# A change to a kernel

A Trainium2 kernel in raw Bass. Each change is traced through the code before it is run; then its result is given, and at the end why.

## The inputs

From the reference program:

~~~python
D_MODEL = 1024
BATCH = 1
SEQ = 256
DEPTH = 1
DEC_BATCH = 8
DEC_SEQ = 4
PAST_LEN = 256
PAGE_SIZE = 128
HEAD_DIM = 64
H_A = 8
HKV_A = 1
G_A = H_A // HKV_A
H_IDX = 8
D_IDX = 64
TOPK_A_MAX = 256
H_B = 8
HKV_B = 2
G_B = H_B // HKV_B
MOBA_BLOCK = 256
TOPK_B = 3
D_FF = 2752
ROPE_THETA = 10000.0
EPS = 1e-6
Q_BLOCK = 128
W_QA = H_A * HEAD_DIM
W_KA = HKV_A * HEAD_DIM
W_VA = HKV_A * HEAD_DIM
W_QI = H_IDX * D_IDX
W_KI = D_IDX
W_WI = H_IDX
W_QB = H_B * HEAD_DIM
W_KB = HKV_B * HEAD_DIM
W_VB = HKV_B * HEAD_DIM
N_IN = W_QA + W_KA + W_VA + W_QI + W_KI + W_WI + W_QB + W_KB + W_VB + 2 * D_MODEL
kernel_name = "hybrid_dsa_moba_macaron_step"
_drawn_inputs = setup_inputs
def setup_inputs(seed: int = 0) -> dict:
    key = jax.random.key(seed)
    ks = jax.random.split(key, 32)
    n_pages = PAST_LEN // PAGE_SIZE
    n_used = DEC_BATCH * n_pages
    n_pool = n_used + n_used // 4
    def nrm(k, shape, scale=1.0):
        return jax.random.normal(k, shape, jnp.float32) * scale
    def gain(k, shape):
        return 1.0 + 0.01 * jax.random.normal(k, shape, jnp.float32)
    page_table = jax.random.permutation(ks[7], n_pool)[:n_used].reshape(DEC_BATCH, n_pages).astype(jnp.int32)
    return {
        "x_prompt": nrm(ks[0], (BATCH, SEQ, D_MODEL)),
        "x_sample": nrm(ks[1], (DEC_BATCH, DEC_SEQ, D_MODEL)),
        "cache_k_a": nrm(ks[2], (DEPTH, n_pool, PAGE_SIZE, HKV_A, HEAD_DIM)),
        "cache_v_a": nrm(ks[3], (DEPTH, n_pool, PAGE_SIZE, HKV_A, HEAD_DIM)),
        "cache_kidx_a": nrm(ks[4], (DEPTH, n_pool, PAGE_SIZE, D_IDX)),
        "cache_k_b": nrm(ks[5], (DEPTH, n_pool, PAGE_SIZE, HKV_B, HEAD_DIM)),
        "cache_v_b": nrm(ks[6], (DEPTH, n_pool, PAGE_SIZE, HKV_B, HEAD_DIM)),
        "page_table": page_table,
        "ffn1_norm": gain(ks[8], (DEPTH, D_MODEL)),
        "ffn1_w_in": nrm(ks[9], (DEPTH, D_MODEL, 2 * D_FF), D_MODEL ** -0.5),
        "ffn1_w_out": nrm(ks[10], (DEPTH, D_FF, D_MODEL), D_FF ** -0.5),
        "mix_norm": gain(ks[11], (DEPTH, D_MODEL)),
        "w_in": nrm(ks[12], (DEPTH, D_MODEL, N_IN), D_MODEL ** -0.5),
        "q_norm_a": gain(ks[13], (DEPTH, HEAD_DIM)),
        "k_norm_a": gain(ks[14], (DEPTH, HEAD_DIM)),
        "q_norm_b": gain(ks[15], (DEPTH, HEAD_DIM)),
        "k_norm_b": gain(ks[16], (DEPTH, HEAD_DIM)),
        "gate_bias": nrm(ks[17], (DEPTH, 2 * D_MODEL), 0.01),
        "w_up_a": nrm(ks[18], (DEPTH, H_A * HEAD_DIM, D_MODEL), (H_A * HEAD_DIM) ** -0.5),
        "w_up_b": nrm(ks[19], (DEPTH, H_B * HEAD_DIM, D_MODEL), (H_B * HEAD_DIM) ** -0.5),
        "w_out": nrm(ks[20], (DEPTH, D_MODEL, D_MODEL), D_MODEL ** -0.5),
        "ffn2_norm": gain(ks[21], (DEPTH, D_MODEL)),
        "ffn2_w_in": nrm(ks[22], (DEPTH, D_MODEL, 2 * D_FF), D_MODEL ** -0.5),
        "ffn2_w_out": nrm(ks[23], (DEPTH, D_FF, D_MODEL), D_FF ** -0.5),
    }
def setup_inputs(seed=0):
    import zlib
    import numpy as np
    out = dict(_drawn_inputs(seed))
    spreads = {}
    factors = {'ffn1_norm': 7.722,
     'mix_norm': 4.898,
     'q_norm_a': 52.953,
     'k_norm_a': 32.371,
     'q_norm_b': 56.998,
     'k_norm_b': 22.032,
     'gate_bias': 64.0,
     'ffn2_norm': 42.088}
    for name, (base, spread) in spreads.items():
        noise = np.random.default_rng([zlib.crc32(name.encode()), seed]).standard_normal(out[name].shape)
        drawn = base * np.exp(spread * noise) if base else spread * noise
        out[name] = __import__('jax').numpy.asarray(drawn.astype(out[name].dtype))
    for name, factor in factors.items():
        out[name] = (out[name] * factor).astype(out[name].dtype)
    return out
~~~

## The kernel

This version passes the check below. Parts that the changes do not touch are left out, as marked.

~~~python
from contextlib import ExitStack
import numpy as np
import concourse.bass as bass
from concourse import mybir
F32 = mybir.dt.float32
F32R = mybir.dt.float32r
BF16 = mybir.dt.bfloat16
I32 = mybir.dt.int32
ALU = mybir.AluOpType
ACT = mybir.ActivationFunctionType
AX = mybir.AxisListType.X
P = 128
EPS = 1e-6
ROPE_THETA = 10000.0
NEG = -float(2.0 ** 100)
TAKEN = -3.0e38
TAKEN_LIMIT = -2.0e38
NP_TOK, N_SEQ, N_NEW = 256, 8, 4
NS_TOK = N_SEQ * N_NEW
N = NP_TOK + NS_TOK
PAST = 256
PAGE = 128
NPG = PAST // PAGE
HD = 64
HEADS = 8
TOPK_PROMPT = NP_TOK // 4
TOPK_SAMPLE = (PAST + N_NEW) // 4
NK_S = PAST + NS_TOK
D = 1024
KB = D // P
DFF = 2752
FB = -(-DFF // P)
FTAIL = DFF - (FB - 1) * P
NR, NU = 6, 4
AHEAD = NU
C_ID, C_SWAP, C_BLK, C_ONE = 0, P, 2 * P, 3 * P
C_COS, C_SIN = 4 * P, 4 * P + N
C_CAUSAL = C_SIN + N
C_MASKS = C_CAUSAL + 2 * P
C_EXP = C_MASKS + NK_S
C_EXPT = C_EXP + 2 * P
C_HSEL = C_EXPT + 2 * NS_TOK
C_ALL = C_HSEL + HEADS
def shape_constants():
    c = np.zeros((P, C_ALL), np.float32)
    half = HD // 2
    inv = (np.float32(ROPE_THETA) ** (-np.arange(half, dtype=np.float32) / np.float32(half))).astype(np.float32)
    pos = np.concatenate([np.arange(NP_TOK), np.tile(PAST + np.arange(N_NEW), N_SEQ)]).astype(np.float32)
    ang = (pos[None, :] * inv[:, None]).astype(np.float32)
    c[:, C_COS:C_COS + N] = np.tile(np.cos(ang), (4, 1))
    c[:, C_SIN:C_SIN + N] = np.tile(np.concatenate([-np.sin(ang), np.sin(ang)]), (2, 1))
# ... lines 52 to 68 left out
def weight_plan():
    units, first = [], {}
# ... lines 71 to 93 left out
    qa, ka, va = 0, wq, wq + wk
    qi = va + wk
    ki = qi + wq
    wi = ki + wk
    qb = wi + HEADS
    kb_ = qb + wq
    vb = kb_ + 2 * HD
    ga = vb + 2 * HD
    def project(*cols):
        units.append((KB, sum(w for w, _ in cols), [(0, P, 0, KB, sum(w for w, _ in cols[:i]), w, "w_in", 0, at)
                                                    for i, (w, at) in enumerate(cols)]))
    for m in range(4):
        project((P, qi + m * P))
    project((HD, ka), (HD, ka))
    project((HD, ki), (HD, ki))
    project((P, kb_))
    project((P, vb))
    project((HD, va), (HEADS, wi))
    for m in range(4):
        project((HD, qb + m * HD), (HD, qb + (m + 4) * HD))
    for m in range(4):
        project((P, qa + m * P))
    for m in range(16):
        project((P, ga + m * P))
# ... lines 118 to 125 left out
    return units, first
def packed_weights(weights):
    units, _ = weight_plan()
    out = np.zeros((len(units), P, KB, P), np.float32)
    for v, (_, _, pieces) in enumerate(units):
        for p0, np_, k0, nk, c0, w, name, r0, s0 in pieces:
            piece = weights[name][r0:r0 + nk * np_, s0:s0 + w].reshape(nk, np_, w)
            out[v, p0:p0 + np_, k0:k0 + nk, c0:c0 + w] = piece.transpose(1, 0, 2)
    return out
U_QI, U_KA, U_KI, U_KB, U_VB, U_VW, U_QB, U_QA, U_GATE, U_END = 0, 4, 5, 6, 7, 8, 9, 13, 17, 33
NORMED = [U_KA, U_KB] + list(range(U_QB, U_QA + 4))
LAST_QUERY = {U_KB: 0, U_QB + 3: 1, U_QA + 3: 2}
ROTATED = [u for u in range(U_GATE) if u not in (U_VB, U_VW)]
GAIN_OF = {U_KA: 41, U_KB: 43} | {u: 42 for u in range(U_QB, U_QB + 4)} | {u: 40 for u in range(U_QA, U_QA + 4)}
GAIN_ROWS = 44
T_VB, T_VA, T_WI, T_ALL = 0, 2 * HD, 3 * HD, 3 * HD + HEADS
X_PARTS = ((0, 2), (2, 4), (4, KB))
WARM = 16
Y_PARTS = ((0, 4), (4, 6), (6, 7), (7, KB))
IDX, MOBA, DSA = 0, 1, 2
N_STEPS = 24
STEPS_OF_SLOT = {12 + i: [2 * i, 2 * i + 1] for i in range(4)} | {17 + 2 * i: [8 + 2 * i, 9 + 2 * i] for i in range(8)}
TOK_SLOT, SCORE_SLOT = 11, 16
ROT_DELAY = 3
SEARCH_SLOT, SEARCH_STEPS = 20, 3
def step_kind(m):
    kind, a = divmod(m, 8)
    return (kind, 1, a) if a < 4 else (kind, 0, a - 4) if a < 6 else (kind, 2, a - 6)
def step_heads(form, i):
    return (i % 2, [i - i % 2, i - i % 2 + 1], 2 * P) if form == 1 else (i, [0, 1, 2, 3], P)
def out_group(m):
    kind, form, i = step_kind(m)
    g = (kind - 1) * 3 + {1: 0, 0: 1, 2: 2}[form]
    return g, i == {1: 3, 0: 1, 2: 1}[form]
def build(nc, a, o):
    units, first = weight_plan()
    ctx = ExitStack()
    with ctx:
        sems = {}
        def sem(name):
            sems[name] = ctx.enter_context(nc.semaphore(name))
            return sems[name]
        here = [-(-nc.sbuf_base // 128) * 128]
        def sb(name, shape, dt=F32, at=None):
            size = int(np.prod(shape[1:])) * (2 if dt == BF16 else 4)
            where = here[0] if at is None else at
            t = nc.alloc_sbuf_tensor_at(name, shape, dt, offset=where)
            if at is None:
                here[0] += -(-size // 32) * 32
            return t, where
        def new(name, shape, dt=F32):
            return sb(name, shape, dt)[0]
# ... lines 178 to 188 left out
        qi, _ = sb("qi", [P, 4, N], at=blk(0))
# ... lines 190 to 196 left out
        kv, _ = sb("kv", [P, 5, N], at=blk(36))
        roots, _ = sb("roots", [P, 2, N], at=blk(41))
# ... lines 199 to 202 left out
        mhi, _ = sb("mhi", [P, KB, N], F32R, at=blk(36))
        mlo, _ = sb("mlo", [P, KB, N], F32R, at=at_kt)
# ... lines 205 to 209 left out
        gains = new("gains", [P, GAIN_ROWS])
# ... lines 211 to 230 left out
        nmax = new("nmax", [P, 4 * N_STEPS])
        rsum = new("rsum", [P, 4 * N_STEPS])
        rinv = new("rinv", [P, 4 * N_STEPS])
        wi_p = new("wi_p", [P, 2, HEADS])
        wsel = new("wsel", [P, 2, HEADS])
        wcol = new("wcol", [P, 2])
        wexp = new("wexp", [P, 2, NS_TOK])
        assert here[0] <= nc.sbuf_usable_end, (here, nc.sbuf_usable_end)
        ps = [ctx.enter_context(nc.psum_tensor(f"ps{i}", [P, 512], F32)) for i in range(8)]
        zloc = ([qi[:, i, :] for i in range(4)] + [kv[:, i, :] for i in range(5)]
                + [qb[:, i, :] for i in range(4)] + [qa[:, i, :] for i in range(4)])
        KT_OF = {IDX: 0, MOBA: 1, DSA: 2}
        Q_OF = {IDX: qi, MOBA: qb, DSA: qa}
        K_OF = {IDX: kv[:, 1, :], MOBA: kv[:, 2, :], DSA: kv[:, 0, :]}
        c_ = lambda at, n, rows_=P: cst[0:rows_, at:at + n]
        raw_in = [sem(f"raw_in{i}") for i in range(NR)]
        (first_in, second_in, consts_in, gains_in, ptab_in, pages_in, out_done) = [sem(s) for s in
            "first_in second_in consts_in gains_in ptab_in pages_in out_done".split()]
        x_in = [sem(f"x_in{i}") for i in range(len(X_PARTS))]
# ... lines 250 to 252 left out
        w_hi, w_lo, unit_done = [sem(s) for s in "w_hi w_lo unit_done".split()]
        first_hi, first_lo, x_squared = [sem(s) for s in "first_hi first_lo x_squared".split()]
        (gate_scaled, silu_done, pair_free, prod_ready, h_hi, h_lo, down_evac) = [sem(s) for s in
            "gate_scaled silu_done pair_free prod_ready h_hi h_lo down_evac".split()]
        (z_ready, zsq_ready, zg_ready, zms_done, zroot_ready, zrstd_ready, zn_ready) = [sem(s) for s in
            "z_ready zsq_ready zg_ready zms_done zroot_ready zrstd_ready zn_ready".split()]
        swapped, rot_ready, rot_cos, z_final = [sem(s) for s in "swapped rot_ready rot_cos z_final".split()]
        (tok_T, tok_ready, va2_ready, wi_ready, wexp_ps, wexp_ready) = [sem(s) for s in
            "tok_T tok_ready va2_ready wi_ready wexp_ps wexp_ready".split()]
        qz_zero, qz_ready = [sem(s) for s in "qz_zero qz_ready".split()]
        (logits_done, max_done, soft_done, rinv_ready, probs_ready, probsT_done, probsT_ready) = [sem(s) for s in
            "logits_done max_done soft_done rinv_ready probs_ready probsT_done probsT_ready".split()]
        pv_done, out_hi, out_lo = [sem(s) for s in "pv_done out_hi out_lo".split()]
        idx_acc, score_ps, score_ready, sel_ready = [sem(s) for s in "idx_acc score_ps score_ready sel_ready".split()]
        (up_b_done, sig_ready, a_gated, b_gated, m_scaled, m_hi, m_lo, o_evac) = [sem(s) for s in
            "up_b_done sig_ready a_gated b_gated m_scaled m_hi m_lo o_evac".split()]
        dve_chain, pool_chain = [sem(s) for s in "dve_chain pool_chain".split()]
        LOOP_UNITS, LOOP_PAIRS = 12, 6
        G_LOOPS = FB // 2 // 3
        G_HEAD = 2
        D_LOOPS = D // P // 4
        FIRST_HALF = KB // 2
        PAGE_DMAS = 16 * 7 * N_SEQ * NPG
        MS_AFTER = (2, 1)
        SQUARES = (KB // 2, KB // 2 + 1, KB // 2 + 2)
        MS_BANK = (7, 0, 7)
        BANKS_FREE = 3
        DOWN_FREE = 3
        UP_A_BANK = (0, 1, 4, 5)
        UP_B_BANK = (7, 6, 2, 3)
        def landed(v):
            return 16 * (v // NR + 1)
        LANDED_A_TURN = 16 * (LOOP_UNITS // NR)
        def x_part(k):
            return next(i for i, (a_, b_) in enumerate(X_PARTS) if a_ <= k < b_)
        def index_among(u, those):
            return those.index(u)
        def sample_columns(ap, kind, s):
            order = "p (b s m t) -> p s m b t" if kind == MOBA else "p (b m s t) -> p s m b t"
            return ap.rearrange(order, b=N_SEQ, m=4, s=2, t=N_NEW)[:, s]
        def z_bank(u):
            return (6, 7, 1, 2)[u] if u < 4 else 6 + u % 2
        def last_of_bank(u):
            return u - 2 if u >= 6 else u - 4
        def out_views(t, bank, kind, form):
            if form < 2:
                return [(t[:, :, form * P:(form + 1) * P], bank[:, :].rearrange("p (m q) -> p m q", m=4))]
            halves = [slice(s * HD, (s + 1) * HD) for s in range(2)]
            return [(t[h, :, NP_TOK:N].rearrange("p m (b t) -> p m b t", t=N_NEW),
                     sample_columns(bank[h, 0:2 * P], kind, s)) for s, h in enumerate(halves)]
        block = ctx.enter_context(nc.Block())
        @block.sync
        def _(sp):
            def load_x(i):
                k0, k1 = X_PARTS[i]
                sp.dma_start(x[:, k0:k1, :], a["x"][:, k0:k1, :]).then_inc(x_in[i], 16)
            def load(v, it=None):
                at = 0 if it is None else LOOP_UNITS * it
                if v >= NR:
                    sp.wait_ge(w_hi, v - NR + 1 + at)
                    sp.wait_ge(w_lo, v - NR + 1 + at)
                nk = units[v][0]
                src = a["weights"][v] if it is None else a["weights"][bass.ds(v + at, 1)].rearrange("u p k c -> (u p) k c")
                if v == 0:
                    half = slice(0, FIRST_HALF)
                    sp.dma_start(raw[:, 0, half, :], src[:, half, :]).then_inc(first_in, 16)
                    load_x(0)
                    load_x(1)
                    sp.dma_start(raw[:, 1, half, :], a["weights"][1][:, half, :]).then_inc(second_in, 16)
                    half = slice(FIRST_HALF, KB)
                    sp.dma_start(raw[:, 0, half, :], src[:, half, :]).then_inc(raw_in[0], 16)
                    load_x(2)
                elif v == 1:
                    half = slice(FIRST_HALF, KB)
                    sp.dma_start(raw[:, 1, half, :], src[:, half, :]).then_inc(raw_in[1], 16)
                else:
                    sp.dma_start(raw[:, v % NR, 0:nk, :], src[:, 0:nk, :]).then_inc(raw_in[v % NR], 16)
            for f in (1, 2):
                g0, d0 = first[f"G{f}"], first[f"D{f}"]
# ... lines 332 to 335 left out
                        load(v, it)
                for v in range(g0 + G_LOOPS * LOOP_UNITS, d0):
                    load(v)
                with sp.Fori(0, D_LOOPS) as it:
                    for v in range(d0, d0 + LOOP_UNITS):
                        load(v, it)
                if f == 1:
                    for v in range(first["P"], first["G2"]):
                        load(v)
            for k0, k1 in Y_PARTS:
                sp.wait_ge(down_evac, DOWN_FREE + KB + k1)
                sp.dma_start(o["y"][:, k0:k1, :], x[:, k0:k1, :]).then_inc(out_done, 16)
            sp.wait_ge(out_done, 16 * (5 + len(Y_PARTS)))
        @block.gpsimd
        def _(pool):
            pool_ops = [0]
            def squares(r, ready, base):
                n = pool_ops[0]
                for k in range(KB + 1):
                    if k < KB:
# ... lines 356 to 358 left out
                        dst = sq_block[k % 2] if k else ssq
                        nc.gpsimd.tensor_tensor(dst, x[:, k, :], x[:, k, :], ALU.mult).then_inc(pool_chain, 1)
                    if k >= 2:
                        pool.wait_ge(pool_chain, n + 2 * k - 2)
# ... lines 363 to 365 left out
            for k in range(0, KB, 2):
                pool.wait_ge(x_squared, k + 2)
                nc.gpsimd.tensor_tensor(sq[:, k, :], sq[:, k, :], sq[:, k + 1, :], ALU.add).then_inc(squares_ready, 1)
            nc.gpsimd.dma_start(ptab[:], a["page_table"].rearrange("a b -> (a b)")[None, :]).then_inc(ptab_in, 16)
            pool.wait_ge(ptab_in, 16)
            n_pool = a["cache_v_a"].shape[0]
# ... lines 372 to 381 left out
            def sample_queries(kind):
                if kind == IDX:
                    nc.gpsimd.memset(qz[:], 0.0).then_inc(qz_zero, 1)
                    pool.wait_ge(qz_zero, 1)
                for s in range(2):
                    half = slice(s * HD, (s + 1) * HD)
                    dst = sample_columns(qz[half, kind, :], kind, s)
                    src = Q_OF[kind][half, :, NP_TOK:N].rearrange("p m (b t) -> p m b t", t=N_NEW)
                    nc.gpsimd.tensor_copy(dst, src).then_inc(qz_ready, 1)
                    pool.wait_ge(qz_ready, 2 * kind + s + 1)
            def weigh(m):
                kind, form, i = step_kind(m)
                nh, w = {1: (2, 2 * P), 0: (4, P), 2: (1, NK_S)}[form]
                pool.wait_ge(rinv_ready, m - 7)
                pool.wait_ge(soft_done, m + 1)
                pv = probs[:, m % 2, 0:nh * w].rearrange("p (h k) -> p h k", h=nh)
                r = rinv[:, 4 * m:4 * m + nh].unsqueeze(2).to_broadcast([P, nh, w])
                nc.gpsimd.tensor_tensor(pv, pv, r, ALU.mult).then_inc(probs_ready, 1)
            for u in range(U_END):
                if u - 1 != NORMED[-1]:
# ... lines 402 to 404 left out
                if u - ROT_DELAY in ROTATED:
                    i = index_among(u - ROT_DELAY, ROTATED)
                    z = zloc[u - ROT_DELAY]
                    pool.wait_ge(swapped, i + 1)
                    nc.gpsimd.tensor_tensor(z, z, c_(C_COS, N), ALU.mult).then_inc(rot_cos, 1)
                    pool.wait_ge(rot_cos, i + 1)
                    pool.wait_ge(rot_ready, i + 1)
                    nc.gpsimd.tensor_tensor(z, z, rot_tmp[:, i % 2, :], ALU.add).then_inc(z_final, 1)
                    if u - ROT_DELAY in LAST_QUERY:
                        pool.wait_ge(z_final, i + 1)
                        sample_queries(LAST_QUERY[u - ROT_DELAY])
                if u - 1 == NORMED[-1]:
                    for m in STEPS_OF_SLOT.get(u, []):
                        weigh(m)
                if u - 1 in NORMED:
                    i = index_among(u - 1, NORMED)
                    pool.wait_ge(zg_ready, i + 1)
                    pool.wait_ge(zrstd_ready, i + 1)
                    nc.gpsimd.tensor_tensor(zloc[u - 1], zloc[u - 1], roots[:, i % 2, :], ALU.mult).then_inc(zn_ready, 1)
                if u == TOK_SLOT:
                    pool.wait_ge(tok_ready, 3)
                    for s in range(2):
                        nc.gpsimd.tensor_copy(va2[:, s * HD:(s + 1) * HD], tok[0:NS_TOK, 2, T_VA:T_WI]).then_inc(va2_ready, 1)
                        pool.wait_ge(va2_ready, s + 1)
            squares(2, o_evac, 0)
        @block.scalar
        def _(act):
            act.dma_start(gains[:], a["gain_cols"]).then_inc(gains_in, 16)
            def split_hi(v, it=0):
                nk, w, _ = units[v]
                act.wait_ge(raw_in[v % NR], landed(v) + LANDED_A_TURN * it)
                if v >= NU:
                    act.wait_ge(unit_done, v - NU + 1 + LOOP_UNITS * it)
                nc.scalar.activation(whi[:, v % NU, 0:nk, 0:w], raw[:, v % NR, 0:nk, 0:w], ACT.Copy)\
                    .then_inc(w_hi, 1)
            def first_split_hi(v, half):
                act.wait_ge(raw_in[v] if half else (first_in, second_in)[v], 16)
                ks = slice(half * FIRST_HALF, (half + 1) * FIRST_HALF)
                nc.scalar.activation(whi[:, v, ks, :], raw[:, v, ks, :], ACT.Copy).then_inc(w_hi if half else first_hi, 1)
            def square(k):
                nc.scalar.activation(sq[:, k, :], x[:, k, :], ACT.Square).then_inc(x_squared, 1)
            preloads = [0]
            act.wait_ge(masks_ready, 1)
            def preload(function):
                c = 5 + preloads[0]
                preloads[0] += 1
                nc.scalar.activation(eps_col[:, c:c + 1], eps_col[:, 0:1], function)
            def root(r):
                act.wait_ge(ms_done, r + 1)
                nc.scalar.activation(rms, ps[MS_BANK[r]][:, 0:N], ACT.Sqrt, bias=eps_col[:, 0:1]).then_inc(root_ready, 1)
            def norm_hi(r, k, it=0):
                if r == 0:
                    act.wait_ge(x_in[x_part(k)], 16)
                elif r == 1:
                    act.wait_ge(down_evac, DOWN_FREE + k + 1 + 4 * it)
                else:
                    act.wait_ge(o_evac, k + 1)
                at = slice(k, k + 1) if isinstance(it, int) else bass.ds(4 * it + k, 1)
                g = slice(KB * r + k, KB * r + k + 1) if isinstance(it, int) else bass.ds(4 * it + KB * r + k, 1)
                nc.scalar.activation(nhi[:, at, :], x[:, at, :], ACT.Copy, scale=gains[:, g]).then_inc(n_hi, 1)
# ... lines 465 to 502 left out
            def gate_up(f):
                for p in range(G_HEAD):
                    pair(f, p)
                with act.Fori(0, G_LOOPS) as it:
                    for p in range(G_HEAD, G_HEAD + LOOP_PAIRS):
                        pair(f, p, it)
                for p in range(G_HEAD + G_LOOPS * LOOP_PAIRS, FB):
                    pair(f, p)
            def down_turn(it):
                v0 = first["D1"]
                for j in range(LOOP_UNITS):
                    if j % 6 >= 4:
                        norm_hi(1, 2 * (j // 6) + j % 6 - 4, it)
                    split_hi(v0 + j + AHEAD, it)
# ... lines 517 to 520 left out
            def evict(m):
                n = m - 8
                act.wait_ge(probsT_done, n + 1)
                if n >= 2:
                    act.wait_ge(pv_done, n - 1)
                if step_kind(m)[1] == 2:
                    nc.scalar.activation(probsT[:, n % 2, 0:256], ps[2 + n % 2][:, 0:256], ACT.Copy)
                    nc.scalar.activation(probsT[0:NS_TOK, n % 2, 256:384], ps[2 + n % 2][0:NS_TOK, 256:384],
                                         ACT.Copy).then_inc(probsT_ready, 1)
                else:
                    nc.scalar.activation(probsT[:, n % 2, :], ps[2 + n % 2][:, :], ACT.Copy).then_inc(probsT_ready, 1)
            def attend(m):
                kind, form, i = step_kind(m)
                nh, w = {1: (2, 2 * P), 0: (4, P), 2: (1, NK_S)}[form]
                if m >= 2:
                    k2, f2, i2 = step_kind(m - 2)
                    if k2 != IDX:
                        act.wait_ge(probsT_done, m - 2 - 8 + 1)
                    elif f2 != 2:
                        act.wait_ge(idx_acc, m - 2 + 1)
                    else:
                        act.wait_ge(score_ps, i2 + 1)
                act.wait_ge(logits_done, m + 1)
                if kind == IDX:
                    nc.scalar.activation(probs[:, m % 2, 0:nh * w], ps[m % 2][:, 0:nh * w], ACT.Relu).then_inc(soft_done, 1)
                else:
                    act.wait_ge(max_done, m - 7)
                    for h in range(nh):
                        ins = nc.scalar.activation(probs[:, m % 2, h * w:(h + 1) * w], ps[m % 2][:, h * w:(h + 1) * w],
                                                   ACT.Exp, bias=nmax[:, 4 * m + h:4 * m + h + 1],
                                                   accum_out=rsum[:, 4 * m + h:4 * m + h + 1])
                    ins.then_inc(soft_done, 1)
            def outputs_hi(m):
                if m >= 8 and out_group(m)[1]:
                    g = out_group(m)[0]
                    kind, form, _ = step_kind(m)
                    act.wait_ge(pv_done, m - 8 + 1)
                    dst_t = bhi if kind == MOBA else ahi
                    for dst, src in out_views(dst_t, ps[5 - g % 2], kind, form):
                        ins = nc.scalar.activation(dst, src, ACT.Copy)
                    ins.then_inc(out_hi, 1)
            for u in range(U_END):
# ... lines 563 to 566 left out
                for m in STEPS_OF_SLOT.get(u, []):
                    if not last_root:
                        attend(m)
                if u == TOK_SLOT:
                    for t in range(3):
                        r = P if t < 2 else NS_TOK
                        act.wait_ge(tok_T, t + 1)
                        nc.scalar.activation(tok[0:r, t, :], ps[(2, 3, 0)[t]][0:r, 0:T_ALL], ACT.Copy).then_inc(tok_ready, 1)
                    act.wait_ge(z_final, index_among(U_KB, ROTATED) + 1)
                    for name, b, w in (("k_a", 0, HD), ("kidx", 1, HD), ("k_b", 2, P), ("v_b", 3, P), ("v_a", 4, HD)):
                        act.dma_start(o[name], kv[0:w, b, :]).then_inc(out_done, 16)
                split_hi(vp + u + AHEAD)
                for m in STEPS_OF_SLOT.get(u, []):
                    outputs_hi(m - 2)
                if u == 0:
                    preload(ACT.Sqrt)
                    root(1)
                if u - 1 in NORMED:
                    i = index_among(u - 1, NORMED)
                    act.wait_ge(zms_done, i + 1)
                    if i >= 2:
                        act.wait_ge(zn_ready, i - 1)
                    nc.scalar.activation(roots[:, i % 2, :], ps[5][:, 0:N], ACT.Sqrt, bias=eps_col[:, 0:1]).then_inc(zroot_ready, 1)
                    if i == len(NORMED) - 1:
                        preload(ACT.Exp)
                if u in NORMED:
                    i = index_among(u, NORMED)
                    z = zloc[u]
                    act.wait_ge(z_ready, u + 1)
                    if i >= 2:
                        act.wait_ge(zms_done, i - 1)
                    nc.scalar.activation(act_tmp[:, i % 2, 0, :], z, ACT.Square).then_inc(zsq_ready, 1)
                    act.wait_ge(zsq_ready, i + 1)
                    nc.scalar.activation(z, z, ACT.Copy, scale=gains[:, GAIN_OF[u]:GAIN_OF[u] + 1]).then_inc(zg_ready, 1)
                if last_root:
                    for m in STEPS_OF_SLOT.get(u, []):
                        attend(m)
            evict(N_STEPS - 2)
            evict(N_STEPS - 1)
            preload(ACT.Sigmoid)
            vu = first["U"]
            def gate(j):
                for b in (j, 8 + j):
                    act.wait_ge(z_ready, U_GATE + b + 1)
                    nc.scalar.activation(gates[:, b, :], gates[:, b, :], ACT.Sigmoid,
                                         bias=gains[:, 24 + b:25 + b]).then_inc(sig_ready, 1)
            gate(0)
            outputs_hi(N_STEPS - 1)
# ... lines 615 to 618 left out
            for j in range(8):
                split_hi(vu + j + AHEAD)
                act.wait_ge(m_scaled, j + 1)
                nc.scalar.activation(mhi[:, j, :], tmp[:, j % 2, 0, :], ACT.Copy).then_inc(m_hi, 1)
                if j < 4:
                    gate(j + 4)
# ... lines 625 to 634 left out
        def _(dve):
            chained = [0]
            def link(ins):
                chained[0] += 1
                ins.then_inc(dve_chain, 1)
                dve.wait_ge(dve_chain, chained[0])
            def split_lo(v, it=0):
                nk, w, _ = units[v]
                dve.wait_ge(w_hi, v + 1 + LOOP_UNITS * it)
                nc.vector.tensor_tensor(wlo[:, v % NU, 0:nk, 0:w], raw[:, v % NR, 0:nk, 0:w],
                                        whi[:, v % NU, 0:nk, 0:w].bitcast(F32), ALU.subtract).then_inc(w_lo, 1)
            def first_split_lo(v, half):
                if half:
                    dve.wait_ge(w_hi, v + 1)
                else:
                    dve.wait_ge(first_hi, v + 1)
                ks = slice(half * FIRST_HALF, (half + 1) * FIRST_HALF)
                nc.vector.tensor_tensor(wlo[:, v, ks, :], raw[:, v, ks, :], whi[:, v, ks, :].bitcast(F32),
                                        ALU.subtract).then_inc(w_lo if half else first_lo, 1)
# ... lines 654 to 660 left out
            def norm_lo(r, k, it=0):
                dve.wait_ge(n_hi, KB * r + k + 1 + 4 * it)
                at = slice(k, k + 1) if isinstance(it, int) else bass.ds(4 * it + k, 1)
                g = slice(KB * r + k, KB * r + k + 1) if isinstance(it, int) else bass.ds(4 * it + KB * r + k, 1)
                nc.vector.scalar_tensor_tensor(nlo[:, at, :], x[:, at, :], gains[:, g], nhi[:, at, :].bitcast(F32),
                                               ALU.mult, ALU.subtract).then_inc(n_lo, 1)
            def inverse_rms(r):
                dve.wait_ge(root_ready, r + 1)
                link(nc.vector.reciprocal(rstd[:], rms))
# ... lines 670 to 715 left out
            def gate_up(f):
                for p in range(G_HEAD):
                    pair(f, p)
                with dve.Fori(0, G_LOOPS) as it:
                    for p in range(G_HEAD, G_HEAD + LOOP_PAIRS):
                        pair(f, p, it)
                for p in range(G_HEAD + G_LOOPS * LOOP_PAIRS, FB):
                    pair(f, p)
            def down_turn(f, it, q0=0):
                v0 = first[f"D{f}"] + 6 * q0
                for j in range(LOOP_UNITS):
                    q, i = divmod(j, 6)
                    if i >= 4:
                        m = i - 4
                        dve.wait_ge(unit_done, v0 + j + 1 + LOOP_UNITS * it)
                        k = 2 * (q0 + q) + m
                        xk = x[:, k:k + 1, :] if isinstance(it, int) else x[:, bass.ds(4 * it + k, 1), :]
                        bank = ps[(6, 4)[q % 2] + m]
                        nc.vector.scalar_tensor_tensor(xk, bank[:, 0:N].unsqueeze(1), 0.5, xk, ALU.mult, ALU.add)\
                            .then_inc(down_evac, 1)
                    if f == 1 and i == 5:
                        norm_lo(1, k - 1, it)
                        norm_lo(1, k, it)
                    if v0 + j + AHEAD < len(units):
                        split_lo(v0 + j + AHEAD, it)
# ... lines 741 to 749 left out
            def search_step(c):
                for work, rounds, final, mask, last_count in searches:
                    r = work.shape[0]
                    if 0 <= c < rounds:
                        link(nc.vector.max(best[0:r, :], work[:]))
                        if c == rounds - 1 and last_count:
                            link(nc.vector.memset(best[0:r, last_count:8], TAKEN))
                        link(nc.vector.match_replace(work[:], best[0:r, :], work[:], TAKEN))
                    if c == rounds:
                        link(nc.vector.tensor_scalar(work[:], work[:], TAKEN_LIMIT, NEG, ALU.is_gt, ALU.mult))
                        nc.vector.tensor_tensor(final[:], work[:], mask, ALU.add).then_inc(sel_ready, 1)
                    c -= rounds + 1
            def attend(m):
                if 8 <= m < N_STEPS:
                    kind, form, i = step_kind(m)
                    nh, w = {1: (2, 2 * P), 0: (4, P), 2: (1, NK_S)}[form]
                    dve.wait_ge(logits_done, m + 1)
                    nc.vector.tensor_reduce(nmax[:, 4 * m:4 * m + nh], ps[m % 2][:, 0:nh * w].rearrange("p (h k) -> p h k", h=nh),
                                            AX, ALU.max, negate=True).then_inc(max_done, 1)
                if m == 8:
                    dve.wait_ge(score_ps, 2)
                    nc.vector.tensor_tensor(acc_s[:], ps[3][0:NS_TOK, 0:NK_S], c_(C_MASKS, NK_S, NS_TOK), ALU.add)\
                        .then_inc(score_ready, 1)
                    dve.wait_ge(score_ready, 1)
# ... lines 774 to 794 left out
            def outputs_lo(m):
                if m >= 8 and out_group(m)[1]:
                    g = out_group(m)[0]
                    kind, form, _ = step_kind(m)
                    dve.wait_ge(out_hi, g + 1)
                    lo_t, hi_t = (blo, bhi) if kind == MOBA else (alo, ahi)
                    for (dst, src), (hi, _) in zip(out_views(lo_t, ps[5 - g % 2], kind, form),
                                                   out_views(hi_t, ps[5 - g % 2], kind, form)):
                        ins = nc.vector.tensor_tensor(dst, src, hi.bitcast(F32), ALU.subtract)
                    ins.then_inc(out_lo, 1)
            for u in range(U_END):
# ... lines 806 to 840 left out
                if u == TOK_SLOT:
# ... lines 842 to 850 left out
                    for g in range(2):
                        nc.vector.tensor_scalar(wexp[:, g, :], c_(C_EXPT + g * NS_TOK, NS_TOK), wcol[:, g:g + 1], None,
                                                ALU.mult).then_inc(wexp_ready, 1)
            vu = first["U"]
            def merged_lo(j):
                dve.wait_ge(m_hi, j + 1)
                nc.vector.tensor_tensor(mlo[:, j, :], tmp[:, j % 2, 0, :], mhi[:, j, :].bitcast(F32), ALU.subtract).then_inc(m_lo, 1)
            def gate_b(j):
                dve.wait_ge(sig_ready, 2 * j + 2)
                dve.wait_ge(up_b_done, j + 1)
                nc.vector.tensor_tensor(gates[:, 8 + j, :], gates[:, 8 + j, :], ps[UP_B_BANK[j % 4]][:, 0:N],
                                        ALU.mult).then_inc(b_gated, 1)
            gate_b(0)
            outputs_lo(N_STEPS - 1)
# ... lines 865 to 867 left out
            for j in range(8):
                dve.wait_ge(unit_done, vu + j + 1)
                nc.vector.tensor_tensor(gates[:, j, :], gates[:, j, :], ps[UP_A_BANK[j % 4]][:, 0:N],
                                        ALU.mult).then_inc(a_gated, 1)
                dve.wait_ge(a_gated, j + 1)
                dve.wait_ge(b_gated, j + 1)
                nc.vector.tensor_tensor(tmp[:, j % 2, 0, :], gates[:, j, :], gates[:, 8 + j, :], ALU.add).then_inc(m_scaled, 1)
                if j < 6:
                    split_lo(vu + j + AHEAD)
                merged_lo(j)
                if 4 <= j + 1 < 8:
                    gate_b(j + 1)
            for j in (6, 7):
                split_lo(vu + j + AHEAD)
            vo = first["O"]
            for j in range(8):
                dve.wait_ge(unit_done, vo + j + 1)
                nc.vector.tensor_tensor(x[:, j, :], ps[7 - j % 2][:, 0:N], x[:, j, :], ALU.add).then_inc(o_evac, 1)
                if j < 6:
                    split_lo(vo + j + AHEAD)
                norm_lo(2, j)
            for j in (6, 7):
                split_lo(vo + j + AHEAD)
            gate_up(2)
            for turn in range(D_LOOPS):
                down_turn(2, 0, 2 * turn)
        @block.tensor
        def _(pe):
            def unit(v, out, xs, it=0, kl=None, start=True, stop=True, x_sem=None, x_base=0, done=None):
                nk, w, _ = units[v]
                if v < 2:
                    pe.wait_ge(first_lo, v + 1)
                else:
                    pe.wait_ge(w_lo, v + 1 + LOOP_UNITS * it)
                ks = range(nk) if kl is None else kl
                for i, k in enumerate(ks):
                    if v < 2 and k == FIRST_HALF:
                        pe.wait_ge(w_lo, v + 1)
                    if x_sem:
                        pe.wait_ge(x_sem, x_base + k + 1)
                    hi, lo, r = xs(k)
                    h, l = whi[0:r, v % NU, k, 0:w], wlo[0:r, v % NU, k, 0:w]
                    nc.tensor.matmul(out[0:w, 0:N], h, hi, start=start and i == 0, stop=False)
                    nc.tensor.matmul(out[0:w, 0:N], h, lo, start=False, stop=False)
                    ins = nc.tensor.matmul(out[0:w, 0:N], l, hi, start=False, stop=stop and done is not False and i == len(ks) - 1)
                if done is not False:
                    ins.then_inc(unit_done if done is None else done, 1)
            def tail_block(v, out):
                last = units[v][0] - 1
                nc.tensor.matmul(out[:, 0:N], whi[:, v % NU, last, :], hhi[:, FB - 1, :], start=False, stop=False)
                nc.tensor.matmul(out[:, 0:N], wlo[:, v % NU, last, :], hhi[:, FB - 1, :],
                                 start=False, stop=True).then_inc(unit_done, 1)
# ... lines 920 to 923 left out
            def mean_square(r):
                if r == 0:
                    pe.wait_ge(consts_in, 16)
                pe.wait_ge(squares_ready, SQUARES[r])
                sums = [sq[:, k, :] for k in range(0, KB, 2)] if r == 0 else [ssq]
                for i, s in enumerate(sums):
                    ins = nc.tensor.matmul(ps[MS_BANK[r]][:, 0:N], c_(C_ONE, P), s, start=i == 0, stop=i == len(sums) - 1)
                ins.then_inc(ms_done, 1)
            normed = lambda k: (nhi[:, k, :], nlo[:, k, :], P)
            def two_units(v, outs, cut, x_base, between=None):
                for g in range(2):
                    unit(v + g, outs[g], normed, kl=range(cut), done=False, x_sem=n_lo, x_base=x_base)
                if between is not None:
                    mean_square(between)
                for g in range(2):
                    unit(v + g, outs[g], normed, kl=range(cut, KB), start=False, x_sem=n_lo, x_base=x_base)
# ... lines 940 to 952 left out
            def gate_up(f, r):
                for p in range(G_HEAD):
                    pair(f, p, r=r if p == 0 else None)
                with pe.Fori(0, G_LOOPS) as it:
                    for p in range(G_HEAD, G_HEAD + LOOP_PAIRS):
                        pair(f, p, it)
                v = first[f"G{f}"] + 2 * (FB - 2)
                for i, (p, g) in enumerate(((FB - 2, 0), (FB - 1, 0), (FB - 2, 1))):
                    if g == 0:
                        pe.wait_ge(pair_free, (f - 1) * FB + p + 1)
                    unit(v + i, ps[2 * (p % 3) + g], normed)
            def down_turn(f, it, q0=0):
                v = first[f"D{f}"] + 6 * q0
                for q in range(2):
                    pe.wait_ge(down_evac, KB * (f - 1) + 2 * (q0 + q) + DOWN_FREE - 2 + 4 * it)
                    for t in range(3):
                        pe.wait_ge(h_lo, (f - 1) * FB + min(FB, KB * (t + 1)))
                        for m in range(2):
                            hidden = lambda k, t=t: (hhi[:, KB * t + k, :], hlo[:, KB * t + k, :], P)
                            unit(v + 6 * q + 2 * t + m, ps[(6, 4)[q] + m], hidden, it, start=t == 0, stop=t == 2,
                                 kl=range(KB if t < 2 else FB - 1 - 2 * KB), done=None if t < 2 else False)
                            if t == 2:
                                tail_block(v + 6 * q + 2 * t + m, ps[(6, 4)[q] + m])
            gate_up(1, 0)
            with pe.Fori(0, D_LOOPS) as it:
                down_turn(1, it)
            def logits(m):
                kind, form, i = step_kind(m)
                banks = (ps[0], ps[1])
                if m:
                    pe.wait_ge(soft_done, m)
                if m == 0:
                    pe.wait_ge(tok_ready, 3)
                if i == 0 and form == 1:
                    pe.wait_ge(z_final, index_among({IDX: U_KI, MOBA: U_QB + 3, DSA: U_QA + 3}[kind], ROTATED) + 1)
                if form == 2:
                    pe.wait_ge(qz_ready, 2 * (kind + 1))
                    pe.wait_ge(pages_in, PAGE_DMAS)
                if m == 8:
                    pe.wait_ge(masks_ready, 5)
                if kind == DSA and i == 0:
                    pe.wait_ge(sel_ready, {1: 1, 0: 2, 2: 3}[form])
                k_new = K_OF[kind]
                if form == 2:
                    for g in range(2):
                        bank = banks[g]
                        if kind != IDX:
                            nc.tensor.matmul(bank[:, 0:NK_S], expb[:, g * P:(g + 1) * P],
                                             masksb[:] if kind == MOBA else sel_s[:], start=True, stop=False)
                        for b in range(4):
                            s = 4 * g + b
                            nc.tensor.matmul(bank[32 * b:32 * b + 32, 0:PAST], qz[:, kind, 32 * s:32 * s + 32],
                                             kt[:, KT_OF[kind], s, :], start=kind == IDX, stop=kind == IDX)
                        nc.tensor.matmul(bank[:, PAST:NK_S], qz[:, kind, g * P:(g + 1) * P], k_new[:, NP_TOK:N],
                                         start=kind == IDX, stop=True).then_inc(logits_done, 1)
                else:
                    _, blocks, w = step_heads(form, i)
# ... lines 1010 to 1025 left out
            def sample_scores():
                pe.wait_ge(wexp_ready, 2)
                for g in range(2):
                    pe.wait_ge(soft_done, 6 + g + 1)
                    nc.tensor.matmul(ps[3][0:NS_TOK, 0:NK_S], wexp[:, g, :], probs[:, g, 0:NK_S],
                                     start=g == 0, stop=g == 1).then_inc(score_ps, 1)
# ... lines 1032 to 1145 left out
            pe.wait_ge(out_lo, 3)
            pe.wait_ge(z_ready, U_END - 1)
            up_b(0)
            outputs(N_STEPS - 2)
            pe.wait_ge(z_ready, U_END)
            up_b(1)
            up_b(2)
# ... lines 1153 to 1157 left out
                    up_b(j)
                    pe.wait_ge(a_gated, j - 3)
                up_a(j)
            vo = first["O"]
            for j in range(8):
                if j >= 2:
                    pe.wait_ge(o_evac, j - 1)
                else:
                    pe.wait_ge(b_gated, 5 + j)
                unit(vo + j, ps[7 - j % 2], lambda k: (mhi[:, k, :], mlo[:, k, :], P), x_sem=m_lo if j == 0 else None)
            gate_up(2, 2)
            down_turn(2, 0, 0)
            down_turn(2, 0, 2)
WIDE_GAINS = "ffn1_norm mix_norm ffn2_norm gate_bias".split()
HEAD_GAINS = "q_norm_a k_norm_a q_norm_b k_norm_b".split()
LAYER_WEIGHTS = "ffn1_w_in ffn1_w_out w_in w_up_a w_up_b w_out ffn2_w_in ffn2_w_out".split()
def kernel(**inputs):
    import concourse.bacc as bacc
    from concourse.bass_utils import run_bass_kernel_spmd
# ... lines 1177 to 1181 left out
    rows = [get(n).reshape(-1, P) for n in WIDE_GAINS] + [np.tile(get(n).reshape(1, HD), (1, 2)) for n in HEAD_GAINS]
# ... lines 1183 to 1192 left out
    a = {n: nc.dram_tensor(f"in_{n}", v.shape, mybir.dt.from_np(v.dtype), kind="ExternalInput").ap()
         for n, v in laid.items()}
    o = {"y": nc.dram_tensor("out_y", (P, KB, N), F32, kind="ExternalOutput").ap()}
    for name, w in (("k_a", HD), ("v_a", HD), ("kidx", HD), ("k_b", P), ("v_b", P)):
        o[name] = nc.dram_tensor(f"out_{name}", (w, N), F32, kind="ExternalOutput").ap()
# ... lines 1198 to 1206 left out
~~~

## The check

Each version is built for the chip and then run in the instruction-level simulator with its race detector on. The run must end, and the outputs must be finite and agree with the reference within bounds. A version can fail by a data race, a semaphore race, a deadlock, NaN or inf, wrong values, a read of memory that it has not written, or a refusal by the build. The simulator fills memory that was never written with NaN and refuses most reads of bytes that still belong to an earlier tile.

## Change 1, to the kernel above

~~~diff
--- before.py
+++ after.py
@@ -104,8 +104,7 @@
                                                     for i, (w, at) in enumerate(cols)]))
     for m in range(4):
         project((P, qi + m * P))
-    project((HD, ka), (HD, ka))
-    project((HD, ki), (HD, ki))
+    project((HD, ka), (HD, ki))
     project((P, kb_))
     project((P, vb))
     project((HD, va), (HEADS, wi))
@@ -132,11 +131,11 @@
             piece = weights[name][r0:r0 + nk * np_, s0:s0 + w].reshape(nk, np_, w)
             out[v, p0:p0 + np_, k0:k0 + nk, c0:c0 + w] = piece.transpose(1, 0, 2)
     return out
-U_QI, U_KA, U_KI, U_KB, U_VB, U_VW, U_QB, U_QA, U_GATE, U_END = 0, 4, 5, 6, 7, 8, 9, 13, 17, 33
-NORMED = [U_KA, U_KB] + list(range(U_QB, U_QA + 4))
+U_QI, U_KAI, U_KB, U_VB, U_VW, U_QB, U_QA, U_GATE, U_END = 0, 4, 5, 6, 7, 8, 12, 16, 32
+NORMED = [U_KAI, U_KB] + list(range(U_QB, U_QA + 4))
 LAST_QUERY = {U_KB: 0, U_QB + 3: 1, U_QA + 3: 2}
 ROTATED = [u for u in range(U_GATE) if u not in (U_VB, U_VW)]
-GAIN_OF = {U_KA: 41, U_KB: 43} | {u: 42 for u in range(U_QB, U_QB + 4)} | {u: 40 for u in range(U_QA, U_QA + 4)}
+GAIN_OF = {U_KAI: 41, U_KB: 43} | {u: 42 for u in range(U_QB, U_QB + 4)} | {u: 40 for u in range(U_QA, U_QA + 4)}
 GAIN_ROWS = 44
 T_VB, T_VA, T_WI, T_ALL = 0, 2 * HD, 3 * HD, 3 * HD + HEADS
 X_PARTS = ((0, 2), (2, 4), (4, KB))
@@ -144,10 +143,10 @@
 Y_PARTS = ((0, 4), (4, 6), (6, 7), (7, KB))
 IDX, MOBA, DSA = 0, 1, 2
 N_STEPS = 24
-STEPS_OF_SLOT = {12 + i: [2 * i, 2 * i + 1] for i in range(4)} | {17 + 2 * i: [8 + 2 * i, 9 + 2 * i] for i in range(8)}
-TOK_SLOT, SCORE_SLOT = 11, 16
+STEPS_OF_SLOT = {11 + i: [2 * i, 2 * i + 1] for i in range(4)} | {16 + 2 * i: [8 + 2 * i, 9 + 2 * i] for i in range(8)}
+TOK_SLOT, SCORE_SLOT = 10, 15
 ROT_DELAY = 3
-SEARCH_SLOT, SEARCH_STEPS = 20, 3
+SEARCH_SLOT, SEARCH_STEPS = 19, 3
 def step_kind(m):
     kind, a = divmod(m, 8)
     return (kind, 1, a) if a < 4 else (kind, 0, a - 4) if a < 6 else (kind, 2, a - 6)
@@ -237,7 +236,7 @@
         wexp = new("wexp", [P, 2, NS_TOK])
         assert here[0] <= nc.sbuf_usable_end, (here, nc.sbuf_usable_end)
         ps = [ctx.enter_context(nc.psum_tensor(f"ps{i}", [P, 512], F32)) for i in range(8)]
-        zloc = ([qi[:, i, :] for i in range(4)] + [kv[:, i, :] for i in range(5)]
+        zloc = ([qi[:, i, :] for i in range(4)] + [kv[:, i, :] for i in (0, 2, 3, 4)]
                 + [qb[:, i, :] for i in range(4)] + [qa[:, i, :] for i in range(4)])
         KT_OF = {IDX: 0, MOBA: 1, DSA: 2}
         Q_OF = {IDX: qi, MOBA: qb, DSA: qa}
@@ -259,6 +258,7 @@
         swapped, rot_ready, rot_cos, z_final = [sem(s) for s in "swapped rot_ready rot_cos z_final".split()]
         (tok_T, tok_ready, va2_ready, wi_ready, wexp_ps, wexp_ready) = [sem(s) for s in
             "tok_T tok_ready va2_ready wi_ready wexp_ps wexp_ready".split()]
+        keys_apart, keys_twice = sem("keys_apart"), sem("keys_twice")
         qz_zero, qz_ready = [sem(s) for s in "qz_zero qz_ready".split()]
         (logits_done, max_done, soft_done, rinv_ready, probs_ready, probsT_done, probsT_ready) = [sem(s) for s in
             "logits_done max_done soft_done rinv_ready probs_ready probsT_done probsT_ready".split()]
@@ -268,6 +268,7 @@
             "up_b_done sig_ready a_gated b_gated m_scaled m_hi m_lo o_evac".split()]
         dve_chain, pool_chain = [sem(s) for s in "dve_chain pool_chain".split()]
         LOOP_UNITS, LOOP_PAIRS = 12, 6
+        KEYS_AFTER = 18
         G_LOOPS = FB // 2 // 3
         G_HEAD = 2
         D_LOOPS = D // P // 4
@@ -279,7 +280,7 @@
         BANKS_FREE = 3
         DOWN_FREE = 3
         UP_A_BANK = (0, 1, 4, 5)
-        UP_B_BANK = (7, 6, 2, 3)
+        UP_B_BANK = (6, 7, 2, 3)
         def landed(v):
             return 16 * (v // NR + 1)
         LANDED_A_TURN = 16 * (LOOP_UNITS // NR)
@@ -342,6 +343,13 @@
                 if f == 1:
                     for v in range(first["P"], first["G2"]):
                         load(v)
+                        if v - first["P"] == KEYS_AFTER:
+                            sp.wait_ge(z_final, index_among(U_KAI, ROTATED) + 1)
+                            for half in range(2):
+                                sp.dma_start(kv[half * HD:(half + 1) * HD, 1, :], kv[HD:P, 0, :]).then_inc(keys_apart, 16)
+                        if v - first["P"] == KEYS_AFTER + 1:
+                            sp.wait_ge(keys_apart, 32)
+                            sp.dma_start(kv[HD:P, 0, :], kv[0:HD, 0, :]).then_inc(keys_twice, 16)
             for k0, k1 in Y_PARTS:
                 sp.wait_ge(down_evac, DOWN_FREE + KB + k1)
                 sp.dma_start(o["y"][:, k0:k1, :], x[:, k0:k1, :]).then_inc(out_done, 16)
@@ -420,7 +428,8 @@
                     i = index_among(u - 1, NORMED)
                     pool.wait_ge(zg_ready, i + 1)
                     pool.wait_ge(zrstd_ready, i + 1)
-                    nc.gpsimd.tensor_tensor(zloc[u - 1], zloc[u - 1], roots[:, i % 2, :], ALU.mult).then_inc(zn_ready, 1)
+                    r = HD if u - 1 == U_KAI else P
+                    nc.gpsimd.tensor_tensor(zloc[u - 1][0:r], zloc[u - 1][0:r], roots[0:r, i % 2, :], ALU.mult).then_inc(zn_ready, 1)
                 if u == TOK_SLOT:
                     pool.wait_ge(tok_ready, 3)
                     for s in range(2):
@@ -573,6 +582,7 @@
                         act.wait_ge(tok_T, t + 1)
                         nc.scalar.activation(tok[0:r, t, :], ps[(2, 3, 0)[t]][0:r, 0:T_ALL], ACT.Copy).then_inc(tok_ready, 1)
                     act.wait_ge(z_final, index_among(U_KB, ROTATED) + 1)
+                    act.wait_ge(keys_apart, 32)
                     for name, b, w in (("k_a", 0, HD), ("kidx", 1, HD), ("k_b", 2, P), ("v_b", 3, P), ("v_a", 4, HD)):
                         act.dma_start(o[name], kv[0:w, b, :]).then_inc(out_done, 16)
                 split_hi(vp + u + AHEAD)
@@ -597,7 +607,8 @@
                         act.wait_ge(zms_done, i - 1)
                     nc.scalar.activation(act_tmp[:, i % 2, 0, :], z, ACT.Square).then_inc(zsq_ready, 1)
                     act.wait_ge(zsq_ready, i + 1)
-                    nc.scalar.activation(z, z, ACT.Copy, scale=gains[:, GAIN_OF[u]:GAIN_OF[u] + 1]).then_inc(zg_ready, 1)
+                    r = HD if u == U_KAI else P
+                    nc.scalar.activation(z[0:r], z[0:r], ACT.Copy, scale=gains[0:r, GAIN_OF[u]:GAIN_OF[u] + 1]).then_inc(zg_ready, 1)
                 if last_root:
                     for m in STEPS_OF_SLOT.get(u, []):
                         attend(m)
@@ -984,7 +995,7 @@
                 if m == 0:
                     pe.wait_ge(tok_ready, 3)
                 if i == 0 and form == 1:
-                    pe.wait_ge(z_final, index_among({IDX: U_KI, MOBA: U_QB + 3, DSA: U_QA + 3}[kind], ROTATED) + 1)
+                    pe.wait_ge(z_final, index_among({IDX: U_KAI, MOBA: U_QB + 3, DSA: U_QA + 3}[kind], ROTATED) + 1)
                 if form == 2:
                     pe.wait_ge(qz_ready, 2 * (kind + 1))
                     pe.wait_ge(pages_in, PAGE_DMAS)
@@ -992,6 +1003,10 @@
                     pe.wait_ge(masks_ready, 5)
                 if kind == DSA and i == 0:
                     pe.wait_ge(sel_ready, {1: 1, 0: 2, 2: 3}[form])
+                if m == 0:
+                    pe.wait_ge(keys_apart, 32)
+                if m == 16:
+                    pe.wait_ge(keys_twice, 16)
                 k_new = K_OF[kind]
                 if form == 2:
                     for g in range(2):
~~~

### Trace

1. Inventory, in diff order.
- `project((HD, ka), (HD, ki))` replaces two units: columns 0–63 are `ka`, 64–127 are `ki`.
- Unit constants: `U_KAI` = 4, `U_KB` = 5, `U_GATE` = 16, `U_END` = 32; `NORMED` and `GAIN_OF` follow.
- `STEPS_OF_SLOT`, `TOK_SLOT`, `SCORE_SLOT` and `SEARCH_SLOT` each move one slot earlier.
- `zloc` skips kv block 1.
- New semaphores are `keys_apart` and `keys_twice`; new constant is `KEYS_AFTER = 18`.
- `UP_B_BANK` changes from (7, 6, 2, 3) to (6, 7, 2, 3).
- Sync queue: two DMAs into kv block 1, later one into kv[64:128, 0].
- Pool and ACT: unit 4's norm multiply and gain copy are restricted to partitions 0–63.
- ACT waits `keys_apart` before the output DMAs.
- PE waits use `U_KAI`, plus `keys_apart` at m = 0 and `keys_twice` at m = 16.

2. Unit numbering. Entries of `zloc` are 4 + 4 + 4 + 4 = 16, equal to `U_GATE`. `U_VB` = 6 lands in kv block 3, `U_VW` = 7 in block 4, `U_KB` = 5 in block 2. The gate units number 16, so 32 = `U_END`. Later `first[...]` values fall by one; the rings use `v % NR` and `v % NU`, and a loop turn of 12 divides by both 6 and 4. The ring arithmetic holds.

3. Projection banks. `z_bank(4)` = 6 with `last_of_bank(4)` = 0, whose bank is 6. `z_bank(5)` = 7 with last 1, bank 7. Unit 6 is bank 6, last 4. The final units are 30 in bank 6 and 31 in bank 7; before the change the final ones were 31 in bank 7 and 32 in bank 6. The parity is now reversed, which explains the `UP_B_BANK` edit.

4. Could the DMAs for the index keys hang? At v = 18 relative, `load` waits `w_hi` for relative unit 12, split by ACT at u = 8. Then Sync waits `z_final` ≥ 5; Pool finishes unit 4 at u = 4 + `ROT_DELAY` = 7. ACT blocks on `keys_apart` at u = 10, before `split_hi` of relative unit 14. Units through 18 are loaded by then, so neither queue needs the blocked one. Load 19 needs unit 13 split, done at u = 9, so `keys_twice` is reachable too. No cycle is found.

5. Are those copies ordered? `z_final` ≥ 5 covers unit 4's final Pool write in kv block 0. Both DMAs read kv[64:128, 0] and write disjoint halves of block 1. The destructive copy into kv[64:128, 0] follows `sp.wait_ge(keys_apart, 32)`. The Trainium skill's DMA page says only the full semaphore count means all data has landed; two DMAs give exactly 32, and 32 is the maximum, so the shared count is sound. Index logits wait 32, and DSA logits, the first users of the duplicated `ka`, wait `keys_twice` ≥ 16. The `k_a` output reads kv[0:64, 0] only, alongside another read. DMA across partition halves is a simple dim-0 copy.

6. Norm of the merged unit. ACT squares all 128 rows into `act_tmp`, and gains only rows 0–63. Pool multiplies rows 0–63 by `roots[0:r]`. Rows 64–127 keep raw `ki`, then all rows rotate, as index keys did before. The constant's block structure is in omitted `shape_constants` lines, but `q` units with two heads per unit rely on the same per-64 mean. Values look right. Semaphore counts keep one increment each.

7. Slots. Former steps at 12 with `TOK_SLOT` 11 become 11 with 10; `U_QB`+3 = 11 and `U_QA`+3 = 15 moved by one as well. `SCORE_SLOT` 15 and the last-norm slot 16 keep their spacing. The uniform shift leaves the relations intact on the printed lines.

8. `UP_B_BANK` at its start. PE waits `z_ready` ≥ 31, so unit 30 in bank 6 is evacuated, and `up_b(0)` targets bank 6. Then `z_ready` ≥ 32 frees bank 7 for `up_b(1)`. That entry closes.

9. `UP_B_BANK` at its end. `gate_b(j)` reads `ps[UP_B_BANK[j % 4]]`: j = 4 is bank 6, j = 5 is bank 7, j = 6 and 7 are banks 2 and 3. The output projection writes `ps[7 - j % 2]`: unit `vo` goes to bank 7, `vo + 1` to bank 6. Its wait is `pe.wait_ge(b_gated, 5 + j)`. For j = 0 this is `b_gated` ≥ 5, which proves `gate_b(0..4)` and so frees bank 6. Bank 7's last reader is `gate_b(5)`, the sixth increment. In the old mapping `gate_b(4)` read bank 7 and 5 matched. Does something else order `gate_b(5)` before `unit(vo, ps[7])`?

10. The other waits of `unit(vo)`. They are `w_lo` ≥ vo + 1, and `m_lo` ≥ 1 before k = 0. In the DVE loop at j = 4 the order is `split_lo(vu + 8)`, `merged_lo(4)`, `gate_b(5)`. With eight up units, vo = vu + 8, so the needed `w_lo` comes before `gate_b(5)`. `m_lo` = 1 comes from j = 0. The first matmul, with `start=True`, thus passes after `b_gated` = 5 (from `gate_b(4)` at DVE j = 3) and that split. Later k values wait for more `m_lo`, but bank 7 has been overwritten by then.

11. Earlier PE waits. The printed ones are `a_gated` ≥ j - 3, at most 4 for j = 7, reached in DVE iteration 3. The hidden body of `up_b` is not printed; reusing a bank four later needs only up to `b_gated` 4. On printed lines nothing supplies 6. DVE itself must still wait `m_hi` ≥ 5 in `merged_lo(4)` before `gate_b(5)`, so the interval is wide. The skill's PSUM page has TensorE write and VectorE read of one bank and quadrant colliding, and demands semaphore guarding by bank. Here the write is also to the very columns 0..287 that `gate_b(5)` has yet to read.

12. Bank 6 for `vo + 1`: `b_gated` ≥ 6 exceeds the needed 5, so it closes. The only unguarded one is bank 7.

13. Weighing. The key copies, slots and norms close. The bank swap fixes the start of the up projection but leaves `7 - j % 2` with thresholds made for the old parity. The overwrite could also give wrong values, but the unordered pair of accesses is what the race detector meets first. The forecast is a data race on PSUM bank 7 between the first output-projection matmul and `gate_b(5)`.

Verdict before the run: it fails with a data race (chance of passing: 7 in 100).

### Result

The version failed with a data race.

~~~text
PsumBankConflict: PSUM bank conflict (core 0): PE WRITE(ps7) and the earlier DVE READ(ps7) both use PSUM bank 7, partitions 0-31, and nothing orders them: the earlier instruction is DVE instruction #431 and engine PE is only synchronized with DVE instructions through #429.
Prior Instruction I-3258 : DVE TensorTensor wait:S[up_b_done]>=6 out=[dt.float32@gates_66_set+3744:[[4608, 128], [1, 288]]] in=[dt.float32@gates_66_set+3744:[[4608, 128], [1, 288]], dt.float32@ps7_set:[[512, 128], [1, 288]]] op=AluOpType.mult  update:S[b_gated]++1
Current Instruction I-6037 :  PE Matmult wait:S[m_lo]>=1 out=[dt.float32@ps7_set:[[512, 128], [1, 288]]] in=[dt.float32r@mhi_72_set:[[2304, 128], [1, 288]], dt.float32r@whi_50_set+3072:[[4096, 128], [1, 128]]] start_tensor_calc=True stop_tensor_calc=False tile_size=(128, 128) tile_position=(0, 0) 
~~~

## Trying a fix

Steps 9 to 11 found this. DVE #431, with its wait `up_b_done` >= 6, is `gate_b(5)` reading `ps7`. PE's Matmult with `m_lo` >= 1 is `unit(vo)`, ordered only through #429. The repair tried here counts the sixth `b_gated` increment before PE overwrites bank 7.

~~~diff
--- before.py
+++ after.py
@@ -1179,5 +1179,5 @@
                     pe.wait_ge(o_evac, j - 1)
                 else:
-                    pe.wait_ge(b_gated, 5 + j)
+                    pe.wait_ge(b_gated, 6)
                 unit(vo + j, ps[7 - j % 2], lambda k: (mhi[:, k, :], mlo[:, k, :], P), x_sem=m_lo if j == 0 else None)
             gate_up(2, 2)
~~~

With `b_gated` >= 6 both `gate_b(4)` in bank 6 and `gate_b(5)` in bank 7 precede `unit(vo)`; unit `vo + 1` keeps its threshold. No cycle appears: `gate_b(5)` needs up projections that PE issued earlier, and ACT's `m_hi` for `merged_lo(4)`. Output banks and the later `MS_BANK` use stay as before the change. The remaining risk is a hidden fault in the second FFN's shifted units, or wrong values from the merged keys. Chance of passing: 87 in 100.

The patched version passed the check.

The pass confirms that counting the sixth `b_gated` increment orders the bank 7 read before `unit(vo)`, and that the check finds no second fault behind it; the patched version was not run on a chip. The patch cures the fault and keeps the whole change. It gives up the overlap of `unit(vo)` with `gate_b(5)`. The bank order of the output projection, changed in PE's write and DVE's read together, is another place to mend; the later use of bank 7 through `MS_BANK` would have to be checked with it.

## Why change 1 failed

The Trainium skill's page on PSUM asks for a semaphore guard by bank and quadrant, so the count has to cover the last read of the very bank that is written next. Before the change `UP_B_BANK` = (7, 6, 2, 3) put `gate_b(4)` on bank 7, and 5 was the right count. A chip could be harmed: a `start=True` matmul may overwrite columns not yet read, and an overlap raises `PSUM_COLLISION`.

The trace in hindsight. Step 9 decided it, by setting the new bank of `gate_b(5)` against a wait of 5 on `b_gated`; step 10 added the DVE order, in which the awaited split comes two instructions before that read. Steps 9, 10 and 12 hold. Step 6 leaned on left-out constants, step 7 on slot code only partly printed, and step 11 on the hidden body of `up_b`; the message settles that last doubt. The patched version keeps the key copies, the slot shift and the bank table, so its pass supports steps 4 to 8 under the simulator.

To carry over. When a change alters which instruction uses which PSUM bank, check the banks at both ends of their use: for each next writer, find which reads its waits cover and whether the last read on its own bank is among them.
